# A change to a kernel

A Trainium2 kernel in Tile. Each change is traced through the code before it is run; then its result is given, and at the end why.

## The inputs

From the reference program:

~~~python
D_MODEL = 1024
BATCH = 1
SEQ = 256
DEPTH = 1
HEAD_DIM = 64
MEM_LEN = 256
NORM_EPS = 1e-6
NEG = -1e30
SCALE = HEAD_DIM ** -0.5
A_HEADS = 4
A_CONFIGS = ((128, 1), (512, 4), (2048, 16))
B_HEADS = 4
SB_BLOCK = 128
C_HEADS = 4
C_KV_HEADS = 2
C_WINDOW = 128
D_HEADS = 4
MOBA_BLOCK = 256
MOBA_TOPK = 3
MOBA_QCHUNK = 16
BAND_BLOCK = 128
REL_BUCKETS = 32
REL_MAX_DIST = 2048
A_BIAS_LO = 0
C_BIAS_LO = A_HEADS
D_BIAS_LO = A_HEADS + C_HEADS
REL_HEADS = A_HEADS + C_HEADS + D_HEADS
X_HEADS = 4
X_HEAD_DIM = 64
X_W = X_HEADS * X_HEAD_DIM
X_SCALE = X_HEAD_DIM ** -0.5
D_FF = 4 * D_MODEL
A_W = A_HEADS * HEAD_DIM
B_W = B_HEADS * HEAD_DIM
C_QW = C_HEADS * HEAD_DIM
C_KVW = C_KV_HEADS * HEAD_DIM
D_W = D_HEADS * HEAD_DIM
IN_WIDTH = 3 * A_W + 3 * B_W + C_QW + 2 * C_KVW + 3 * D_W
MIX_WIDTH = A_W + B_W + C_QW + D_W
kernel_name = "hybrid_dilated_stickbreak_swa_moba_block"
_drawn_inputs = setup_inputs
def setup_inputs(seed: int = 0) -> dict:
    key = jax.random.key(seed)
    ks = jax.random.split(key, 17)
    f32 = jnp.float32
    def nrm(k, shape, scale):
        return jax.random.normal(k, shape, f32) * scale
    def gain(k, shape):
        return 1.0 + 0.02 * jax.random.normal(k, shape, f32)
    return {
        "x": nrm(ks[0], (BATCH, SEQ, D_MODEL), 1.0),
        "mem": nrm(ks[1], (BATCH, MEM_LEN, D_MODEL), 1.0),
        "rel_table": nrm(ks[2], (REL_BUCKETS, REL_HEADS), 0.5),
        "g_mix": gain(ks[3], (DEPTH, D_MODEL)),
        "w_in": nrm(ks[4], (DEPTH, D_MODEL, IN_WIDTH), D_MODEL ** -0.5),
        "g_group": gain(ks[5], (DEPTH, MIX_WIDTH)),
        "sinks": nrm(ks[6], (DEPTH, C_HEADS), 0.5),
        "w_out": nrm(ks[7], (DEPTH, MIX_WIDTH, D_MODEL), MIX_WIDTH ** -0.5),
        "g_cross": gain(ks[8], (DEPTH, D_MODEL)),
        "g_mem": gain(ks[9], (DEPTH, D_MODEL)),
        "w_xq": nrm(ks[10], (DEPTH, D_MODEL, X_W), D_MODEL ** -0.5),
        "w_xkv": nrm(ks[11], (DEPTH, D_MODEL, 2 * X_W), D_MODEL ** -0.5),
        "w_xo": nrm(ks[12], (DEPTH, X_W, D_MODEL), X_W ** -0.5),
        "g_mlp": gain(ks[13], (DEPTH, D_MODEL)),
        "w_up": nrm(ks[14], (DEPTH, D_MODEL, D_FF), D_MODEL ** -0.5),
        "w_down": nrm(ks[15], (DEPTH, D_FF, D_MODEL), D_FF ** -0.5),
        "g_final": gain(ks[16], (D_MODEL,)),
    }
def setup_inputs(seed=0):
    import zlib
    import numpy as np
    out = dict(_drawn_inputs(seed))
    spreads = {}
    factors = {'g_group': 3.573,
     'sinks': 8.0,
     'g_cross': 8.0,
     'g_mem': 8.0,
     'g_mlp': 9.764,
     'g_final': 8.136}
    for name, (base, spread) in spreads.items():
        noise = np.random.default_rng([zlib.crc32(name.encode()), seed]).standard_normal(out[name].shape)
        drawn = base * np.exp(spread * noise) if base else spread * noise
        out[name] = __import__('jax').numpy.asarray(drawn.astype(out[name].dtype))
    for name, factor in factors.items():
        out[name] = (out[name] * factor).astype(out[name].dtype)
    return out
~~~

## The kernel

This version passes the check below.

~~~python
import math
from contextlib import ExitStack
import numpy as np
import concourse.bass as bass
import concourse.tile as tile
from concourse import mybir
from concourse.masks import make_identity
from concourse._compat import with_exitstack
F32 = mybir.dt.float32
F32R = mybir.dt.float32r
BF16 = mybir.dt.bfloat16
AF = mybir.ActivationFunctionType
ALU = mybir.AluOpType
PSUM = bass.MemoryType.PSUM
P = 128
S = 256
D = 1024
KB = D // P
FF = 4096
E = 64
EPS = 1e-6
RAW = 4
SPL = 15
MLP_RANK = 20.0
LEAD = 0.6
NPRE = 1
WARM = 30
FRONT = 20.0
EARLY = 1.0
NUDGE = 0.5
LAST = 2
SPLIT = 640
LASTC = 768
BIG = 1e30
KINDS = "FSSSMSSSSMSSSSFF"
STRIP = 384
NROW = 13
def _constants():
    d = np.arange(STRIP) - 127
    n = np.maximum(d, 0)
    nf = np.maximum(n, 1).astype(np.float32)
    large = 16 + (np.log(nf / np.float32(16)) / np.float32(math.log(2048 / 16)) * np.float32(16)).astype(np.int32)
    bucket = np.where(n < 16, n, np.minimum(large, 31))
    onehot = np.zeros((32, STRIP), np.float32)
    cols = np.arange(STRIP)[d >= 0]
    onehot[bucket[cols], cols] = -1.0
    cnt = ((d >= 0) & (d <= 128)).astype(np.int64) + ((d >= 0) & (d % 4 == 0)) + ((d >= 0) & (d % 16 == 0))
    mask = np.zeros((NROW, STRIP), np.float32)
    mask[0:4] = np.where(cnt > 0, -np.log(np.maximum(cnt, 1)), BIG)
    mask[4:8] = np.where((d >= 0) & (d < 128), 0.0, BIG)
    mask[8:12] = np.where(d >= 0, 0.0, BIG)
    mask[12] = np.where(d > 0, 0.0, BIG)
    return onehot, mask
class Buf:
    def __init__(self, plan, pool, shape, dtype, tag, bufs=1):
        self.pool, self.shape, self.dtype, self.tag, self.bufs = pool, list(shape), dtype, tag, bufs
        self.real = None
        self.parts = {}
        self.left = 0
        self.slot = None
        self.seq = plan.made.get(tag, 0)
        plan.made[tag] = self.seq + 1
        plan.slots.setdefault(tag, [0.0] * bufs)
    @property
    def t(self):
        if self.real is None:
            self.real = self.pool.tile(self.shape, self.dtype, tag=self.tag, name=f"{self.tag}_{self.seq}", bufs=self.bufs)
        return self.real
    def __getitem__(self, idx):
        return self.t[idx]
class Plan:
    CROSS = 0.2
    FIFO = ("raw", "w")
    DMA = 0.95
    FIRST = {"DMA": 1.7, "PE": 1.1, "ACT": 0.6, "DVE": 0.6, "POOL": 0.6}
    REFILL = 1.1
    SLACK = {"DVE": 0.3, "ACT": 0.4, "PE": 0.15}
    IDLE = 50.0
    def __init__(self):
        self.ops, self.made, self.slots = [], {}, {}
        self.fixed, self.boost, self.nudge = None, 0.0, 0.0
    def add(self, eng, cost, fn, r=(), w=(), alt=None):
        op = {"i": len(self.ops), "eng": eng, "cost": cost, "fn": fn, "pre": set(), "suc": [], "fixed": self.fixed, "boost": self.boost, "nudge": self.nudge, "alt": alt, "bufs": []}
        for keys, writes in ((r, False), (w, True)):
            for key in keys:
                buf, part = key if isinstance(key, tuple) else (key, None)
                if buf not in op["bufs"]:
                    op["bufs"].append(buf)
                for p, (last, readers) in buf.parts.items():
                    if part is None or p is None or p == part:
                        if last is not None:
                            op["pre"].add(last)
                        if writes:
                            op["pre"].update(readers)
        for keys, writes in ((r, False), (w, True)):
            for key in keys:
                buf, part = key if isinstance(key, tuple) else (key, None)
                if writes:
                    if part is None:
                        buf.parts.clear()
                    buf.parts[part] = (op["i"], [])
                else:
                    buf.parts.setdefault(part, (None, []))[1].append(op["i"])
        op["pre"].discard(op["i"])
        for buf in op["bufs"]:
            buf.left += 1
        for p in op["pre"]:
            self.ops[p]["suc"].append(op["i"])
        self.ops.append(op)
        return op
    def gap(self, a, eng):
        if a["eng"] == "DMA":
            return self.DMA
        return 0.0 if a["eng"] == eng else self.CROSS
    def arrange(self):
        ops = self.ops
        for op in reversed(ops):
            op["level"] = op["cost"] + op["boost"] + max((self.gap(op, ops[s]["eng"]) + ops[s]["level"] for s in op["suc"]), default=0)
        for op in ops:
            op["rank"] = 1e6 if op["eng"] == "DMA" else (op["level"] if op["fixed"] is None else op["fixed"]) + op["nudge"]
        free = dict(self.FIRST)
        able = {eng: [] for eng in free}
        wait = {op["i"]: len(op["pre"]) for op in ops}
        nexts = {tag: 0 for tag in self.made}
        order = []
        def enable(op):
            for eng in [op["eng"]] + ([op["alt"][0]] if op["alt"] else []):
                able[eng].append(op)
        def price(op, eng):
            return op["cost"] if eng == op["eng"] else op["alt"][1]
        def start(op, eng):
            at = free[eng]
            for p in op["pre"]:
                at = max(at, ops[p]["end"] + self.gap(ops[p], eng))
            taken = {}
            for buf in op["bufs"]:
                if buf.slot is None:
                    slots, n = sorted(self.slots[buf.tag]), taken.get(buf.tag, 0)
                    taken[buf.tag] = n + 1
                    if len(slots) <= n or buf.tag in self.FIFO and nexts[buf.tag] + n != buf.seq:
                        return None
                    at = max(at, slots[n] + (self.REFILL if eng == "DMA" and slots[n] else 0.0))
            return at
        for op in ops:
            if not op["pre"]:
                enable(op)
        while len(order) < len(ops):
            best = None
            for eng, cand in able.items():
                found = [(at, op) for op in cand for at in (start(op, eng),) if at is not None]
                if found:
                    t = min(at for at, _ in found)
                    slack = self.SLACK.get(eng, 1e-9)
                    at, op = max((x for x in found if x[0] <= t + slack),
                                 key=lambda x: (x[1]["rank"] - self.IDLE * (x[0] - t), -x[1]["i"]))
                    if best is None or (at, at + price(op, eng)) < best[:2]:
                        best = (at, at + price(op, eng), eng, op)
            assert best is not None, [o["eng"] for c in able.values() for o in c]
            at, end, eng, op = best
            for cand in able.values():
                if op in cand:
                    cand.remove(op)
            free[eng] = end
            op["at"], op["end"] = at, end
            if eng != op["eng"]:
                op["eng"], op["cost"], op["fn"] = op["alt"]
            order.append(op)
            for buf in op["bufs"]:
                if buf.slot is None:
                    buf.slot = True
                    self.slots[buf.tag].remove(min(self.slots[buf.tag]))
                    nexts[buf.tag] += 1
                buf.left -= 1
                if not buf.left:
                    self.slots[buf.tag].append(end + self.CROSS)
            for s in op["suc"]:
                wait[s] -= 1
                if not wait[s]:
                    enable(ops[s])
        return sorted(order, key=lambda op: op["at"])
    def issue(self):
        for op in self.arrange():
            if op["fn"] is not None:
                op["fn"]()
@with_exitstack
def trunk(ctx: ExitStack, tc: tile.TileContext, a: dict, out: bass.AP):
    nc = tc.nc
    ET = mybir.EngineType
    ctx.enter_context(tc.manual_schedule(engines={ET.PE, ET.Activation, ET.DVE, ET.Pool, ET.SP}))
    sb = ctx.enter_context(tc.tile_pool(name="sb", bufs=1))
    ps = ctx.enter_context(tc.tile_pool(name="ps", bufs=1, space=PSUM))
    dram = ctx.enter_context(tc.tile_pool(name="dram", bufs=1, space=bass.MemoryType.DRAM))
    plan = Plan()
    def buf(tag, shape, dtype=F32, bufs=1, pool=sb):
        return Buf(plan, pool, shape, dtype, tag, bufs)
    def pst(n=1):
        return buf("ps", [P, 512], F32, 4, ps)
    def acct():
        return buf("acc", [P, 512], F32, 4, ps)
    def act(n, fn, r, w, aps=0):
        plan.add("ACT", 0.02 + n * 0.00093 + 0.1 * aps, fn, r, w)
    def dve(n, fn, r, w, rate=1.05):
        plan.add("DVE", 0.065 + n * rate * 1e-3, fn, r, w)
    def copy(n, out_, in_, r, w):
        plan.add("DVE", 0.065 + n * 1.05e-3, lambda: nc.vector.tensor_copy(out_(), in_()), r, w,
                 ("ACT", 0.02 + n * 0.00093, lambda: nc.scalar.activation(out_(), in_(), AF.Copy)))
    def pool(cost, fn, r, w):
        plan.add("POOL", cost, fn, r, w)
    def pe(cost, fn, r, w):
        plan.add("PE", cost, fn, r, w)
    def dma(nbytes, fn, r, w):
        plan.add("DMA", max(0.06, nbytes / 360e3), fn, r, w)
    def dma_late(nbytes, fn, r, w):
        plan.add("POOL", 1.0, fn, r, w)
        plan.add("DMA", max(0.06, nbytes / 360e3), None, [], w)
    def row(ap, p=P):
        return bass.AP(tensor=ap.tensor, offset=ap.offset, ap=[[0, p], [1, ap.shape[-1]]])
    def tsl(t):
        return slice(t * P, (t + 1) * P)
    def nsl(n):
        return slice(n * 512, (n + 1) * 512)
    act(1300, lambda: nc.scalar.preload_act_table_set("natural_log_exp_and_others"), [], [])
    w_in, w_out = a["w_in"][0], a["w_out"][0]
    w_xq, w_xkv, w_xo = a["w_xq"][0], a["w_xkv"][0], a["w_xo"][0]
    w_up, w_down = a["w_up"][0], a["w_down"][0]
    def cols(w, c0, n=256):
        return w.rearrange("(kb p) c -> p kb c", p=P)[:, :, c0:c0 + n]
    def rows(w, r0, n=256):
        return w[r0:r0 + n, :].rearrange("(rb p) c -> p rb c", p=P)
    units = {}
    for i, n in enumerate(("aq", "ak", "av", "bq", "bk", "bv", "cq", "ckv", "dq", "dk", "dv")):
        units[n] = cols(w_in, 256 * i)
    for i in range(4):
        units["out", i] = rows(w_out, 256 * i)
    units["xk"], units["xv"], units["xq"], units["xo"] = cols(w_xkv, 0), cols(w_xkv, 256), cols(w_xq, 0), rows(w_xo, 0)
    for i in range(16):
        units["up", i], units["down", i] = cols(w_up, 256 * i), rows(w_down, 256 * i)
    parts = {}
    def load(u, *which):
        n, c = units[u].shape[1] // 2, units[u].shape[2]
        got = parts.setdefault(u, ([], n))[0]
        for part in which or range(2):
            raw = buf("raw", [P, n, c], F32, RAW)
            hi, lo = buf("w", [P, n, c], F32R, SPL), buf("w", [P, n, c], F32R, SPL)
            dma(n * c * 512, lambda raw=raw, part=part: nc.sync.dma_start(raw.t, units[u][:, part * n:(part + 1) * n]), [], [raw])
            if u == "cq":
                def view(z, r):
                    return z.t[:, :, tsl(r)].rearrange("p k (g e) -> p k g e", g=2)
                def src(z, r):
                    return z.t.rearrange("p k (g r e) -> p k r g e", g=2, r=2)[:, :, r]
                for r in range(2):
                    act(512, lambda raw=raw, hi=hi, r=r: nc.scalar.activation(view(hi, r), src(raw, r), AF.Copy),
                        [raw], [(hi, r)])
                    dve(512, lambda raw=raw, hi=hi, lo=lo, r=r: nc.vector.tensor_sub(
                        view(lo, r), src(raw, r), view(hi, r).bitcast(F32)), [raw, (hi, r)], [(lo, r)])
            else:
                act(1024, lambda raw=raw, hi=hi: nc.scalar.activation(hi.t, raw.t, AF.Copy), [raw], [hi])
                dve(1024, lambda raw=raw, hi=hi, lo=lo: nc.vector.tensor_sub(lo.t, raw.t, hi.t.bitcast(F32)), [raw, hi], [lo])
            got.append((hi, lo))
    def wt(u, k):
        got, n = parts[u]
        return got[k // n], k % n
    xt = []
    for t in range(2):
        xt.append(buf(f"x{t}", [P, D]))
    def load_x(t):
        dma(P * D * 4, lambda: nc.sync.dma_start(xt[t].t, a["x"][0, tsl(t), :]), [], [xt[t]])
    GN = ("g_mix", "g_cross", "g_mem", "g_mlp")
    grow = [buf("grow0", [KB, P]), buf("grow1", [3 * KB, P])]
    def load_gain(i, eng):
        j = max(i - 1, 0) * KB
        dma(4096, lambda: eng.dma_start(
            grow[i > 0].t[j:j + KB, :], a[GN[i]][0].rearrange("(k p) -> k p", p=P)), [], [(grow[i > 0], i)])
    load_x(0)
    load_gain(0, nc.scalar)
    load("av", 0)
    load_x(1)
    load("av", 1)
    ident, mhalf, warm = buf("ident", [P, P]), buf("mhalf", [P, 1]), buf("warm", [P, 512], BF16)
    pool(0.5, lambda: make_identity(nc, ident.t), [], [ident])
    pool(0.05, lambda: nc.gpsimd.memset(mhalf.t, -0.5), [], [mhalf])
    dve(512, lambda: nc.vector.memset(warm.t, 0.0), [], [warm])
    onehot, rel, smask = buf("q", [32, STRIP], F32, 2), buf("rel", [32, NROW]), buf("k", [NROW, STRIP], F32, 2)
    sink, nsink = buf("sink", [P, 4]), buf("nsink", [P, 4])
    pool(0.05, lambda: nc.gpsimd.memset(rel.t, 0.0), [], [rel])
    dma_late(40000, lambda: nc.gpsimd.dma_start(onehot.t, a["onehot"]), [], [onehot])
    dma_late(20000, lambda: nc.gpsimd.dma_start(rel[:, 0:12], a["rel_table"]), [], [rel])
    dma_late(20000, lambda: nc.gpsimd.dma_start(smask.t, a["smask"]), [], [smask])
    dma_late(20000, lambda: nc.gpsimd.dma_start(sink.t, row(a["sinks"])), [], [sink])
    load("aq")
    for i in range(1, 4):
        load_gain(i, nc.sync)
    vx = buf("vx", [P, 2, 4, E + 1])
    pool(0.1, lambda: nc.gpsimd.memset(vx[:, :, :, E:E + 1], 1.0), [], [(vx, 0), (vx, 1)])
    def warm_up(n):
        wps = acct()
        plan.fixed = -1.0
        for _ in range(n):
            pe(0.11, lambda: nc.tensor.matmul(wps[:, 0:P], warm[:, 0:P], warm[:, 0:P], start=True, stop=True), [warm], [wps])
        plan.fixed = None
    warm_up(WARM)
    gT = [buf("gT0", [P, 1, KB]), buf("gT1", [P, 3, KB])]
    def gains_T(i):
        n = grow[i].shape[0]
        gps = pst()
        pe(0.1, lambda: nc.tensor.transpose(gps[:, 0:n], grow[i].t, ident[0:n, 0:n]), [grow[i], ident], [gps])
        act(n, lambda: nc.scalar.activation(gT[i].t.rearrange("p g k -> p (g k)"), gps[:, 0:n], AF.Copy), [gps], [gT[i]])
    gains_T(0)
    def rstd_of(ssq, n):
        v, r = buf("var", [P, 1], F32, 4), buf("rstd", [P, 1], F32, 16)
        dve(1, lambda: nc.vector.tensor_scalar(v.t, ssq.t, 1.0 / n, EPS, op0=ALU.mult, op1=ALU.add), [ssq], [v])
        pool(0.5, lambda: nc.gpsimd.tensor_tensor(r.t, v.t, mhalf.t, op=ALU.pow), [v, mhalf], [r])
        return r
    def rstd_row(src, view, n):
        sq, ssq = buf("sq", [P, D], BF16, 1), buf("ssq", [P, 1], F32, 4)
        act(n, lambda: nc.scalar.activation(sq[:, 0:n], view(), AF.Square, accum_out=ssq.t), [src], [sq, ssq], 1)
        return rstd_of(ssq, n)
    def pair(tag, n, bufs):
        return tuple(buf(tag + x, [P, n, S], F32R, bufs) for x in ("hi", "lo"))
    def split_to(hl, key, sl, src, view, n):
        hi, lo = hl
        act(n, lambda: nc.scalar.activation(hi.t[sl], view(), AF.Copy), [src], [(hi, key)])
        dve(n, lambda: nc.vector.tensor_sub(lo.t[sl], view(), hi.t[sl].bitcast(F32)), [src, (hi, key)], [(lo, key)])
    def transpose(dst, src, view, n, keys):
        def go():
            for k in range(n):
                nc.tensor.transpose(dst[:, tsl(k)], view()[:, tsl(k)], ident.t)
        pe(0.109 * n, go, [ident] + keys, [dst])
    def gained_T(x, g, hl, t):
        tmp = buf("tmp", [P, KB, P], F32, 3)
        for n in range(2):
            ks = slice(4 * n, 4 * n + 4)
            pt = pst()
            transpose(pt, x, lambda n=n: x[:, nsl(n)], 4, [(x, n)])
            dve(512, lambda ks=ks, pt=pt: nc.vector.tensor_tensor(
                tmp[:, ks, :], pt.t.rearrange("p (k t) -> p k t", k=4), gT[g > 0][:, max(g - 1, 0), ks, None].to_broadcast([P, 4, P]),
                op=ALU.mult), [pt, gT[g > 0]], [(tmp, n)])
            split_to(hl, (t, n), (slice(None), ks, tsl(t)), (tmp, n), lambda ks=ks: tmp[:, ks, :], 512)
    def mm3(dst, l, r, start, stop):
        (lh, ll), (rh, rl) = l, r
        nc.tensor.matmul(dst, lh, rh, start=start, stop=False)
        nc.tensor.matmul(dst, lh, rl, start=False, stop=False)
        nc.tensor.matmul(dst, ll, rh, start=False, stop=stop)
    def both(hl, *idx):
        return tuple(z.t[idx] for z in hl)
    ALL = slice(None)
    def proj_T(dst, view, u, i, hT, price=0.327):
        for k in range(KB):
            w, j = wt(u, k)
            pe(price, lambda w=w, j=j, k=k: mm3(view(), both(w, ALL, j, tsl(i)), both(hT, ALL, k, ALL), k == 0, k == KB - 1),
               [*w] + [(z, (t, k // 4)) for z in hT for t in range(2)], [dst])
    def proj(dst, view, u, hT, t):
        for k in range(KB):
            w, j = wt(u, k)
            pe(0.327, lambda w=w, j=j, k=k: mm3(view(), both(hT, ALL, k, tsl(t)), both(w, ALL, j), k == 0, k == KB - 1),
               [*w] + [(z, (t, k // 4)) for z in hT], [dst])
    h1 = pair("hT", KB, 2)
    r1 = []
    for t in range(2):
        gained_T(xt[t], 0, h1, t)
        r1.append(rstd_row(xt[t], lambda t=t: xt[t].t, D))
    rq, rk = buf("rq", [P, S]), buf("rk", [P, S])
    pr = pst()
    def spread():
        for t in range(2):
            nc.tensor.transpose(pr[:, tsl(t)], r1[t].t.to_broadcast([P, P]), ident.t)
    pe(0.22, spread, [*r1, ident], [pr])
    act(256, lambda: nc.scalar.activation(rk.t, pr[:, 0:S], AF.Copy), [pr], [rk])
    act(256, lambda: nc.scalar.activation(rq.t, pr[:, 0:S], AF.Copy, scale=-0.125), [pr], [rq])
    bias = {gi: buf("w", [P, 4, S], F32, SPL) for gi in (0, 2, 3)}
    bias[1] = buf("past", [P, 1, S])
    dve(4, lambda: nc.vector.tensor_scalar(nsink.t, sink.t, -1.0, None, op0=ALU.mult), [sink], [nsink])
    pst0 = pst()
    dstrip = buf("dstrip", [NROW, STRIP], pool=dram)
    pe(0.65, lambda: nc.tensor.matmul(pst0[:NROW, :STRIP], rel.t, onehot.t, start=True, stop=True), [rel, onehot], [pst0])
    dve(STRIP, lambda: nc.vector.tensor_add(smask.t, pst0[:NROW, :STRIP], smask.t), [pst0, smask], [smask])
    dma_late(20000, lambda: nc.gpsimd.dma_start(dstrip.t, smask.t), [smask], [dstrip])
    def project(gi):
        n = "abcd"[gi]
        q, k = buf("q", [P, 2, S], F32, 2), buf("k", [P, 2, S], F32, 2)
        names = (n + "q", n + "k" if gi != 2 else "ckv")
        v = buf("v4", [P, 2, 4, E + 1], F32, 2) if gi != 2 else buf("v2", [P, 2, 2, E + 1])
        pool(0.1, lambda: nc.gpsimd.memset(v[:, :, :, E:E + 1], 1.0), [], [(v, 0), (v, 1)])
        def values():
            if gi:
                load(n + "v")
            for t in range(2):
                pv = acct()
                if gi:
                    proj(pv, lambda pv=pv: pv[:, 0:256], n + "v", h1, t)
                else:
                    for half in range(2):
                        for p in ((0, 0), (1, 0), (0, 1)):
                            for kk in range(4 * half, 4 * half + 4):
                                w, j = wt("av", kk)
                                pe(0.109, lambda p=p, kk=kk, w=w, j=j, t=t, pv=pv: nc.tensor.matmul(
                                    pv[:, 0:256], h1[p[0]][:, kk, tsl(t)], w[p[1]][:, j], start=kk == 0 and p == (0, 0),
                                    stop=kk == KB - 1 and p == (0, 1)), [w[p[1]], (h1[p[0]], (t, half))], [pv])
                act(256, lambda t=t, pv=pv: nc.scalar.activation(
                    v[:, t, :, 0:E], pv[:, 0:256].rearrange("p (h e) -> p h e", h=4), AF.Copy, scale=r1[t].t),
                    [pv, r1[t]], [(v, t)], 1)
        if gi == 0:
            values()
        for u, z, r in zip(names, (q, k), (rq, rk)):
            if u != "aq":
                load(u)
            acc = acct()
            for i in range(2):
                proj_T(acc, lambda acc=acc, i=i: acc[:, i * S:(i + 1) * S], u, i, h1)
            dve(512, lambda z=z, r=r, acc=acc: nc.vector.tensor_tensor(
                z.t, acc.t.rearrange("p (i t) -> p i t", i=2), r[:, None, :].to_broadcast([P, 2, S]), op=ALU.mult),
                [acc, r], [z])
        if gi == 2:
            pt = pst()
            transpose(pt, k, lambda: k[:, 1, :], 2, [k])
            for t in range(2):
                act(128, lambda t=t: nc.scalar.activation(
                    v[:, t, :, 0:E], pt[:, tsl(t)].rearrange("p (g e) -> p g e", g=2), AF.Copy), [pt], [(v, t)])
        elif gi:
            values()
        return q, k, v
    def own(h):
        return h // 2, h // 2, h % 2
    def grouped(h):
        return h % 2, 0, h // 2
    def transpose_probs(w, t):
        res = []
        for g in range(t + 1):
            pt, sT = pst(), buf("pT", [P, 4, P], F32, 3)
            heads = range(4) if t == 0 else (2 * g, 2 * g + 1)
            def go(pt=pt, heads=heads):
                for i, (h, j) in enumerate((h, j) for h in heads for j in range(t + 1)):
                    nc.tensor.transpose(pt[:, tsl(i)], w[:, h, tsl(j)], ident.t)
            pe(0.436, go, [ident] + [(w, h) for h in heads], [pt])
            copy(512, lambda sT=sT: sT.t, lambda pt=pt: pt.t.rearrange("p (i t) -> p i t", i=4), [pt], [sT])
            for i in range(len(heads)):
                res.append([(sT, i * (t + 1) + j) for j in range(t + 1)])
        return res
    def weigh(pT, v, kv, vkeys):
        py = pst()
        def view():
            return py[:, 0:4 * (E + 1)].rearrange("p (h e) -> p h e", h=4)
        for h in range(4):
            def go(h=h):
                for j, (z, i) in enumerate(pT[h]):
                    nc.tensor.matmul(view()[:, h, :], z[:, i, :], v[:, j, kv(h), :], start=j == 0, stop=j == len(pT[h]) - 1)
            pe(0.205 * len(pT[h]), go, [z for z, _ in pT[h]] + vkeys, [py])
        return py, view
    def divided(py, view, extra=None):
        y, rd = buf("y", [P, 4, E], F32, 2), buf("rd", [P, 4], F32, 4)
        if extra is None:
            dve(30, lambda: nc.vector.reciprocal(rd.t, view()[:, :, E]), [py], [rd])
        else:
            dve(4, lambda: nc.vector.tensor_add(extra.t, view()[:, :, E], extra.t), [py, extra], [extra])
            dve(30, lambda: nc.vector.reciprocal(rd.t, extra.t), [extra], [rd])
        dve(256, lambda: nc.vector.tensor_tensor(y.t, view()[:, :, 0:E], rd[:, :, None].to_broadcast([P, 4, E]), op=ALU.mult),
            [py, rd], [y])
        return y
    def flat(y):
        return y.t.rearrange("p h e -> p (h e)")
    def rows_of(half):
        return slice(half * E, half * E + E)
    def stack_k(k, view, n):
        ks = buf("ks", [P, 4, S], F32R, 1)
        for half in range(2):
            own, other, at = rows_of(half), rows_of(1 - half), slice(half, 2 * n, 2)
            act(n * S, lambda own=own, at=at: nc.scalar.activation(ks[own, at, :], view()[own, 0:n, :], AF.Copy), [k], [(ks, half)])
            dve(n * S, lambda own=own, other=other, at=at: nc.vector.tensor_sub(
                ks[other, at, :], view()[own, 0:n, :], ks[own, at, :].bitcast(F32)), [k, (ks, half)], [(ks, half)])
        return ks
    def stack_q(q, view):
        qs, ql = buf("qs", [P, 4, P], F32R, 1), lows[len(turns) % 2]
        turns.append(ql)
        for half in range(2):
            own, other, at = rows_of(half), rows_of(1 - half), slice(half, 4, 2)
            for r in (own, other):
                act(256, lambda r=r, own=own, at=at: nc.scalar.activation(qs[r, at, :], view()[own], AF.Copy), [q], [(qs, half)])
            dve(256, lambda own=own, at=at: nc.vector.tensor_sub(
                ql[own, at, :], view()[own], qs[own, at, :].bitcast(F32)), [q, (qs, half)], [(ql, half)])
        return qs, ql
    def stacked(dst, q, i, ks, j):
        qs, ql = q
        nc.tensor.matmul(dst, qs[:, i, :], ks[:, j, :], start=True, stop=False)
        nc.tensor.matmul(dst, ql[:, i, :], ks[:, j, :], start=False, stop=True)
    lows, turns = [buf(f"ql{i}", [P, 4, P], F32R) for i in range(2)], []
    for z in lows:
        pool(0.6, lambda z=z: nc.gpsimd.memset(z.t.bitcast(F32), 0.0), [], [z])
    g_group = buf("w", [P, D], F32, SPL)
    def attend(gi, t, q, k, v, yT):
        place = grouped if gi == 2 else own
        n = (t + 1) * P
        pz = [pst(), pst()]
        def zv(half, slot):
            return pz[half][:, slot * n:(slot + 1) * n]
        if t:
            ks, qs = stack_k(k, lambda: k.t, 1 if gi == 2 else 2), stack_q(q, lambda: q[:, :, tsl(1)])
            for half in range(2):
                def go(half=half):
                    for h in range(4):
                        qi, ki, hf = place(h)
                        if hf == half:
                            stacked(zv(half, qi), qs, 2 * qi + half, ks, 2 * ki + half)
                pe(0.436, go, [*qs, ks], [pz[half]])
        else:
            def go():
                for i in range(2):
                    for h in range(4):
                        qi, ki, half = place(h)
                        if qi == i:
                            hs = slice(half * E, half * E + E)
                            nc.tensor.matmul(zv(half, qi), q[hs, qi, tsl(t)], k[hs, ki, 0:n], start=True, stop=True)
            pe(0.872, go, [q, k], pz)
        w = buf("w4", [P, 4, n], F32, 2) if t else buf("w2", [P, 4, n], F32, 2)
        extra = None
        if gi == 1:
            c = buf("w4", [P, 4, n], F32, 2) if t else buf("w2", [P, 4, n], F32, 2)
            def mask():
                return bias[1][:, 0, 0:n][:, None, ::-1].to_broadcast([P, 2, n])
            for half in range(2):
                hk = [half, half + 2]
                wk, ck = [(w, h) for h in hk], [(c, h) for h in hk]
                def wh(half=half):
                    return w[:, half::2]
                def ch(half=half):
                    return c[:, half::2]
                dve(2 * n, lambda half=half, wh=wh: nc.vector.tensor_tensor(
                    wh(), pz[half][:, 0:2 * n].rearrange("p (i s) -> p i s", i=2), mask(), op=ALU.add), [pz[half], bias[gi]], wk)
                dve(2 * n, lambda wh=wh, ch=ch: nc.vector.tensor_scalar(ch(), wh(), -30.0, None, op0=ALU.max), wk, ck, 0.53)
                act(2 * n, lambda ch=ch: nc.scalar.activation(ch(), ch(), AF.Exp, scale=-1.0), ck, ck)
                act(2 * n, lambda ch=ch: nc.scalar.activation(ch(), ch(), AF.Ln, bias=1.0), ck, ck)
                dve(2 * n, lambda wh=wh, ch=ch: nc.vector.scalar_tensor_tensor(
                    ch(), wh(), -1.0, ch(), op0=ALU.mult, op1=ALU.max), wk + ck, ck)
                for h in hk:
                    dve(n, lambda h=h: nc.vector.tensor_tensor_scan(
                        c[:, h, ::-1], c[:, h, ::-1], c[:, h, ::-1], 0.0, op0=ALU.add, op1=ALU.bypass), [(c, h)], [(c, h)], 2.08)
                dve(2 * n, lambda wh=wh, ch=ch: nc.vector.tensor_tensor(ch(), wh(), ch(), op=ALU.add), wk + ck, ck)
                act(2 * n, lambda wh=wh, ch=ch: nc.scalar.activation(wh(), ch(), AF.Exp, scale=-1.0), ck, wk)
        else:
            nm = buf("nm", [P, 4], F32, 4)
            for h in range(4):
                qi, _, half = place(h)
                dve(n, lambda h=h, qi=qi, half=half: nc.vector.tensor_tensor_reduce(
                    out=w[:, h, :], in0=zv(half, qi), in1=bias[gi][:, h, 0:n][:, ::-1], op0=ALU.add, op1=ALU.min,
                    scale=1.0, scalar=nsink[:, h:h + 1] if gi == 2 else 3.0e38, accum_out=nm[:, h:h + 1]),
                    [pz[half], bias[gi]] + ([nsink] if gi == 2 else []), [(w, h), (nm, h)])
                act(n, lambda h=h: nc.scalar.activation(w[:, h, :], w[:, h, :], AF.Exp, bias=nm[:, h:h + 1], scale=-1.0),
                    [(w, h), (nm, h)], [(w, h)], 1)
            if gi == 2:
                extra = buf("extra", [P, 4], F32, 2)
                dve(4, lambda: nc.vector.tensor_add(extra.t, nm.t, sink.t), [nm, sink], [extra])
                act(4, lambda: nc.scalar.activation(extra.t, extra.t, AF.Exp), [extra], [extra])
        pT = transpose_probs(w, t)
        py, view = weigh(pT, v, (lambda h: h // 2) if gi == 2 else (lambda h: h), [(v, j) for j in range(t + 1)])
        if gi == 1:
            y = buf("y", [P, 4, E], F32, 2)
            copy(256, lambda: y.t, lambda: view()[:, :, 0:E], [py], [y])
        else:
            y = divided(py, view, extra)
        r = rstd_row(y, lambda: flat(y), 256)
        yn = buf("yn", [P, 256], F32, 2)
        dve(256, lambda: nc.vector.scalar_tensor_tensor(
            yn.t, flat(y), r.t, g_group[:, gi * 256:(gi + 1) * 256], op0=ALU.mult, op1=ALU.mult), [y, r, g_group], [yn])
        plan.boost = FRONT * (gi == 0) + EARLY * (1 - t)
        rows_T(yn, lambda: yn.t, yT, t)
        plan.boost = 0.0
    def rows_T(z, view, hl, t):
        pt = pst()
        transpose(pt, z, view, 2, [z])
        split_to(hl, t, (ALL, ALL, tsl(t)), pt, lambda: pt[:, 0:256].rearrange("p (k t) -> p k t", k=2), 256)
    def rows_mm(acc, hl, u, t, c0, c1, first, last):
        for j in range(2):
            w, k = wt(u, j)
            pe(0.65 * (c1 - c0) / 512, lambda w=w, k=k, j=j: mm3(
                acc[:, 0:c1 - c0], both(hl, ALL, j, tsl(t)), both(w, ALL, k, slice(c0, c1)), first and j == 0, last and j == 1),
               [*w] + [(z, t) for z in hl], [acc])
    yT = []
    qkv = project(0)
    gains_T(1)
    def toeplitz(gi, r0, n):
        def go():
            src = dstrip.t
            nc.gpsimd.dma_start(bias[gi].t, bass.AP(tensor=src.tensor, offset=src.offset + r0 * STRIP,
                                                    ap=[[1, P], [STRIP, n], [1, S]]))
        dma_late(n * P * S * 4, go, [dstrip], [bias[gi]])
    toeplitz(0, 0, 4)
    toeplitz(1, 12, 1)
    dma(P * D * 4, lambda: nc.sync.dma_start(g_group.t, row(a["g_group"])), [], [g_group])
    for gi in range(4):
        nxt = project(gi + 1) if gi < 3 else None
        if gi in (1, 2):
            toeplitz(gi + 1, 4 * gi, 4)
        if gi == 1:
            mem = [buf("tmp", [P, D], F32, 3) for _ in range(2)]
            for t in range(2):
                dma(P * D * 4, lambda t=t: nc.sync.dma_start(mem[t].t, a["mem"][0, tsl(t), :]), [], [mem[t]])
        yT.append(pair("yT", 2, 5))
        for t in range(2):
            attend(gi, t, *qkv, yT[gi])
        qkv = nxt
    mT = pair("hT", KB, 2)
    for t in range(2):
        r = rstd_row(mem[t], lambda t=t: mem[t].t, D)
        dve(1024, lambda t=t, r=r: nc.vector.tensor_scalar(mem[t].t, mem[t].t, r.t, None, op0=ALU.mult), [mem[t], r], [mem[t]], 0.53)
        gained_T(mem[t], 2, mT, t)
    pacc = [[acct() for n in range(2)] for t in range(2)]
    for gi in range(4):
        load(("out", gi))
    for u in ("xk", "xq", "xv", "xo"):
        load(u)
    for gi in range(4):
        for t in range(2):
            for n in range(2):
                rows_mm(pacc[t][n], yT[gi], ("out", gi), t, 512 * n, 512 * n + 512, gi == 0, gi == 3)
    pk = pst()
    for i in range(2):
        proj_T(pk, lambda i=i: pk[:, i * S:(i + 1) * S], "xk", i, mT)
    kx = stack_k(pk, lambda: pk.t.rearrange("p (i t) -> p i t", i=2), 2)
    for t in range(2):
        pv = pst()
        proj(pv, lambda pv=pv: pv[:, 0:256], "xv", mT, t)
        act(256, lambda t=t, pv=pv: nc.scalar.activation(
            vx[:, t, :, 0:E], pv[:, 0:256].rearrange("p (h e) -> p h e", h=4), AF.Copy), [pv], [(vx, t)])
    def residual(acc, t, r=None):
        for n in range(2):
            dve(512, lambda n=n: nc.vector.tensor_add(xt[t][:, nsl(n)], acc[n].t, xt[t][:, nsl(n)]), [acc[n], (xt[t], n)], [(xt[t], n)])
    h2, oT = pair("hT", KB, 2), pair("yT", 2, 5)
    h3 = pair("hT", KB, 2)
    r3 = []
    for t in range(2):
        plan.nudge = NUDGE * (1 - t)
        residual(pacc[t], t)
        gained_T(xt[t], 1, h2, t)
        r2, rs = rstd_row(xt[t], lambda t=t: xt[t].t, D), buf("rs", [P, 1], F32, 2)
        pool(0.1, lambda r2=r2, rs=rs: nc.gpsimd.tensor_scalar(rs.t, r2.t, -0.125, None, op0=ALU.mult), [r2], [rs])
        pq = pst()
        proj(pq, lambda pq=pq: pq[:, 0:256], "xq", h2, t)
        q2 = buf("yn", [P, 256], F32, 2)
        act(256, lambda q2=q2, pq=pq, rs=rs: nc.scalar.activation(q2.t, pq[:, 0:256], AF.Copy, scale=rs.t), [pq, rs], [q2], 1)
        pt = pst()
        transpose(pt, q2, lambda q2=q2: q2.t, 2, [q2])
        qs = stack_q(pt, lambda pt=pt: pt[:, 0:256].rearrange("p (i t) -> p i t", i=2))
        w, nm = buf("w4", [P, 4, S], F32, 2), buf("nm", [P, 4], F32, 4)
        pzs = [pst(), pst()]
        for half in range(2):
            def go(half=half, pzs=pzs, qs=qs):
                for g in range(2):
                    stacked(pzs[half][:, g * S:(g + 1) * S], qs, 2 * g + half, kx, 2 * g + half)
            pe(0.436, go, [*qs, kx], [pzs[half]])
        for half, pz in enumerate(pzs):
            dve(512, lambda half=half, pz=pz, nm=nm: nc.vector.tensor_reduce(
                nm[:, half::2], pz.t.rearrange("p (g s) -> p g s", g=2), axis=mybir.AxisListType.X, op=ALU.min),
                [pz], [(nm, half), (nm, half + 2)])
            for g in range(2):
                h = 2 * g + half
                act(256, lambda h=h, g=g, pz=pz, w=w, nm=nm: nc.scalar.activation(
                    w[:, h, :], pz[:, g * S:(g + 1) * S], AF.Exp, bias=nm[:, h:h + 1], scale=-1.0), [pz, (nm, h)], [(w, h)], 1)
        pT = transpose_probs(w, 1)
        py, view = weigh(pT, vx, lambda h: h, [(vx, 0), (vx, 1)])
        o = divided(py, view)
        rows_T(o, lambda o=o: flat(o), oT, t)
        acc = [acct(), acct()]
        for n in range(2):
            rows_mm(acc[n], oT, "xo", t, 512 * n, 512 * n + 512, True, True)
        residual(acc, t)
        plan.boost = LEAD * (1 - t)
        gained_T(xt[t], 3, h3, t)
        plan.boost = 0.0
        r = rstd_row(xt[t], lambda t=t: xt[t].t, D)
        plan.nudge = 0.0
        r3.append(buf("r3", [P, 1], F32, 2))
        pool(0.1, lambda t=t, r=r: nc.gpsimd.tensor_tensor(r3[t].t, r.t, r.t, op=ALU.mult), [r], [r3[t]])
    plan.fixed = MLP_RANK
    g_final = buf("w", [P, D], F32, SPL)
    dma(P * D * 4, lambda: nc.sync.dma_start(g_final.t, row(a["g_final"])), [], [g_final])
    def up_rows(i, hid, t):
        pu = pst()
        proj(pu, lambda: pu[:, 0:256], ("up", i), h3, t)
        r = buf("yn", [P, 256], F32, 2)
        act(256, lambda: nc.scalar.activation(r.t, pu[:, 0:256], AF.Relu), [pu], [r])
        dve(256, lambda: nc.vector.tensor_mul(r.t, r.t, r.t), [r], [r])
        rows_T(r, lambda: r.t, hid, t)
    def up(i, hid):
        pu, r = pst(), buf("q", [P, 2, S], F32, 2)
        for j in range(2):
            proj_T(pu, lambda j=j: pu[:, j * S:(j + 1) * S], ("up", i), j, h3, 0.355)
        act(512, lambda: nc.scalar.activation(r.t, pu.t.rearrange("p (i t) -> p i t", i=2), AF.Relu), [pu], [r])
        dve(512, lambda: nc.vector.tensor_mul(r.t, r.t, r.t), [r], [r])
        hi, lo = hid
        act(512, lambda: nc.scalar.activation(hi.t, r.t, AF.Copy), [r], [hi])
        dve(512, lambda: nc.vector.tensor_sub(lo.t, r.t, hi.t.bitcast(F32)), [r, hi], [lo])
    p = {}
    for n in (2, 3, 4, 5):
        p[n] = acct()
    for n in (1, 6, 7):
        p[n] = pst()
    mixed = [i for i in range(16) if KINDS[i] in "SM"]
    final = [i for i in range(16) if KINDS[i] == "F"]
    begun, left, right = set(), {}, {}
    over = {n: [i for i in mixed if KINDS[i] == "S" or n in (2, 3, 4, 5)][-1] if n in (1, 5, 6, 7) else -1 for n in p}
    def load_s(i):
        raw = buf(("hThi", "hTlo")[len(right) % 2], [P, 4, 512], F32, 2)
        u = units["down", i]
        for j in range(2):
            dma(P * D * 4, lambda j=j: nc.sync.dma_start(
                raw[:, 2 * j:2 * j + 2].rearrange("p n c -> p (n c)"), u[:, j]), [oT[1]], [(raw, j)])
        s, z = buf("tmp", [P, 2, 512], F32, 3), buf("tmp", [P, 2, 512], F32, 3)
        def split(n, tags, key, view):
            hi, lo = (buf(tag, [P, n, 512], F32R, bufs) for tag, bufs in tags)
            act(512 * n, lambda: nc.scalar.activation(hi.t, view(), AF.Copy), [key], [hi])
            dve(512 * n, lambda: nc.vector.tensor_sub(lo.t, view(), hi.t.bitcast(F32)), [key, hi], [lo])
            return hi, lo
        w2 = (("w", SPL), ("w", SPL))
        b00 = split(1, (("pT", 3), ("w2", 2)), (raw, 0), lambda: raw[:, 0:1])
        b1 = split(2, w2, (raw, 1), lambda: raw[:, 2:4])
        dve(1024, lambda: nc.vector.tensor_sub(s.t, raw[:, 1:2].to_broadcast([P, 2, 512]), raw[:, 0:4:3]), [raw], [s])
        t13 = split(2, w2, s, lambda: s.t)
        dve(512, lambda: nc.vector.tensor_sub(z[:, 0], raw[:, 3], s[:, 0]), [(raw, 1), s], [(z, 0)])
        dve(512, lambda: nc.vector.tensor_sub(z[:, 1], raw[:, 2], z[:, 0]), [(raw, 1), (z, 0)], [(z, 1)])
        t24 = split(2, w2, z, lambda: z.t)
        right[i] = {1: (b00, 0), 2: (b1, 0), 3: (b1, 1), 5: (t13, 0), 7: (t13, 1), 6: (t24, 0), 4: (t24, 1)}
    def up_s(i):
        pu, z = pst(), buf("w4", [P, 8, P], F32, 2)
        for j in range(2):
            proj_T(pu, lambda j=j: pu[:, j * S:(j + 1) * S], ("up", i), j, h3, 0.355)
        base = lambda: z[:, 0:4].rearrange("p i t -> p (i t)")
        act(512, lambda: nc.scalar.activation(base(), pu.t, AF.Relu), [pu], [(z, 0)])
        act(512, lambda: nc.scalar.activation(base(), base(), AF.Square), [(z, 0)], [(z, 0)])
        b = tuple(buf("yT" + x, [P, 4, P], F32R, 5) for x in ("hi", "lo"))
        act(512, lambda: nc.scalar.activation(b[0].t, z[:, 0:4], AF.Copy), [(z, 0)], [b[0]])
        dve(512, lambda: nc.vector.tensor_sub(b[1].t, z[:, 0:4], b[0].t.bitcast(F32)), [(z, 0), b[0]], [b[1]])
        if KINDS[i] == "S":
            m = 4
            dve(128, lambda: nc.vector.tensor_add(z[:, 4], z[:, 1], z[:, 3]), [(z, 0)], [(z, 1)])
            dve(256, lambda: nc.vector.tensor_sub(z[:, 5:7], z[:, 1:5:3], z[:, 0:1].to_broadcast([P, 2, P])), [(z, 0), (z, 1)], [(z, 2)])
            dve(128, lambda: nc.vector.tensor_sub(z[:, 7], z[:, 2], z[:, 6]), [(z, 0), (z, 2)], [(z, 3)])
        else:
            m = 2
            dve(256, lambda: nc.vector.tensor_sub(z[:, 4:6], z[:, 0:4:2], z[:, 1:4:2]), [(z, 0)], [(z, 1)])
        c = tuple(buf("yT" + x, [P, m, P], F32R, 5) for x in ("hi", "lo"))
        act(128 * m, lambda: nc.scalar.activation(c[0].t, z[:, 4:4 + m], AF.Copy), [(z, 1), (z, 2), (z, 3)][:m - 1], [c[0]])
        dve(128 * m, lambda: nc.vector.tensor_sub(c[1].t, z[:, 4:4 + m], c[0].t.bitcast(F32)),
            [(z, 1), (z, 2), (z, 3)][:m - 1] + [c[0]], [c[1]])
        left[i] = b, c
    def into(i, n, hl, at, wr, cs):
        first, last = n not in begun, over[n] == i
        begun.add(n)
        pe(0.70, lambda: mm3(p[n].t, both(hl, ALL, at), tuple(cs(x.t) for x in wr), first, last), [*hl, *wr], [p[n]])
    def down_s(i):
        b, c = left[i]
        for n, hl, at in ((1, b, 0), (2, b, 2), (3, c, 3), (5, c, 0), (7, c, 1), (6, c, 2), (4, b, 3)):
            wr, k = right[i][n]
            into(i, n, hl, at, wr, lambda x, k=k: x[:, k])
    def down_m(i):
        b, c = left[i]
        for j in range(2):
            w, k = wt(("down", i), j)
            for n, hl, at, half in ((2, b, 2 * j, 0), (4, b, 2 * j + 1, 0), (3, c, j, 1), (5, b, 2 * j + 1, 1)):
                into(i, n, hl, at, w, lambda x, k=k, half=half: x[:, k, nsl(half)])
    def gather():
        c1, u2, u3, u4, u5 = (buf(tag, [P, 512], F32, n) for tag, n in (("q", 2), ("k", 2), ("q", 2), ("k", 2), ("pT", 3)))
        act(512, lambda: nc.scalar.activation(c1.t, p[1].t, AF.Copy), [p[1]], [c1])
        for o, l, r in ((u2, p[6], c1), (u3, p[7], u2), (u4, p[5], u2), (u5, p[5], u3)):
            dve(512, lambda o=o, l=l, r=r: nc.vector.tensor_add(o.t, l.t, r.t), [l, r], [o])
        for t, n, u in ((0, 0, c1), (0, 1, u4), (1, 0, u3), (1, 1, u5)):
            dve(512, lambda t=t, n=n, u=u: nc.vector.scalar_tensor_tensor(
                xt[t][:, nsl(n)], u.t, r3[t].t, xt[t][:, nsl(n)], op0=ALU.mult, op1=ALU.add), [u, r3[t], (xt[t], n)], [(xt[t], n)])
    hid = {}
    for i in range(NPRE):
        load(("up", i))
        hid[i] = pair("yT", 2, 5)
    for t in range(2):
        for i in range(NPRE):
            up_rows(i, hid[i], t)
    for i in range(NPRE, 16):
        load(("up", i))
        if KINDS[i] == "F":
            hid[i] = pair("yT", 2, 5)
            up(i, hid[i])
        else:
            up_s(i)
        if i > NPRE:
            k = i - 1
            if KINDS[k] == "S":
                load_s(k)
                down_s(k)
            elif KINDS[k] == "M":
                load(("down", k))
                down_m(k)
            if k == mixed[-1]:
                gather()
                pieces = [[(p[2], 0, 512), (p[3], 512, D)], [(p[4], 0, 512), (acct(), 512, LASTC), (pst(), LASTC, D)]]
    for f, i in enumerate(final):
        load(("down", i))
        if f < len(final) - LAST:
            for t in range(2):
                for acc, c0, c1 in pieces[t]:
                    rows_mm(acc, hid[i], ("down", i), t, c0, c1, f == 0 and t == 1 and c0 > 0, False)
    for t in range(2):
        o, x = buf("tmp", [P, KB, P], F32, 3), xt[t]
        ssq, pre, var = buf("ssq3", [P, 4], F32, 2), buf("ssq", [P, 1], F32, 4), buf("var", [P, 1], F32, 4)
        sq, r = buf("sq", [P, D], BF16, 1), buf("rstd", [P, 1], F32, 16)
        for c, (acc, c0, c1) in enumerate(pieces[t]):
            cs, n = slice(c0, c1), c0 // 512
            for i in final[-LAST:]:
                rows_mm(acc, hid[i], ("down", i), t, c0, c1, False, i == final[-1])
            def ov(cs=cs, o=o):
                return o.t.rearrange("p k t -> p (k t)")[:, cs]
            dve(c1 - c0, lambda acc=acc, t=t, x=x, cs=cs, c0=c0, c1=c1: nc.vector.scalar_tensor_tensor(
                x[:, cs], acc[:, 0:c1 - c0], r3[t].t, x[:, cs], op0=ALU.mult, op1=ALU.add),
                [acc, r3[t], (x, n)], [(x, c0)])
            if c1 == D and t == 1:
                dve(c1 - c0, lambda x=x, cs=cs, c=c, sq=sq, ssq=ssq: nc.vector.tensor_tensor_reduce(
                    out=sq[:, cs], in0=x[:, cs], in1=x[:, cs], op0=ALU.mult, op1=ALU.add, scale=1.0, scalar=0.0,
                    accum_out=ssq[:, c:c + 1]), [(x, c0)], [sq, (ssq, c)])
            else:
                act(c1 - c0, lambda x=x, cs=cs, c=c, sq=sq, ssq=ssq: nc.scalar.activation(
                    sq[:, cs], x[:, cs], AF.Square, accum_out=ssq[:, c:c + 1]), [(x, c0)], [sq, (ssq, c)], 1)
            if c1 < D:
                if c == 0:
                    dve(1, lambda ssq=ssq, pre=pre: nc.vector.tensor_scalar(
                        pre.t, ssq[:, 0:1], 1.0 / D, EPS, op0=ALU.mult, op1=ALU.add), [(ssq, 0)], [pre])
                else:
                    dve(1, lambda ssq=ssq, pre=pre, c=c: nc.vector.scalar_tensor_tensor(
                        pre.t, ssq[:, c:c + 1], 1.0 / D, pre.t, op0=ALU.mult, op1=ALU.add), [(ssq, c), pre], [pre])
            else:
                dve(1, lambda ssq=ssq, pre=pre, c=c, var=var: nc.vector.scalar_tensor_tensor(
                    var.t, ssq[:, c:c + 1], 1.0 / D, pre.t, op0=ALU.mult, op1=ALU.add), [(ssq, c), pre], [var])
                pool(0.5, lambda var=var, r=r: nc.gpsimd.tensor_tensor(r.t, var.t, mhalf.t, op=ALU.pow), [var, mhalf], [r])
            plan.nudge = -1.0
            dve(c1 - c0, lambda cs=cs, x=x, ov=ov: nc.vector.tensor_mul(ov(), x[:, cs], g_final[:, cs]),
                [(x, c0), g_final], [(o, n)])
            plan.nudge = 0.0
        def ov(c0, c1, o=o):
            return o.t.rearrange("p k t -> p (k t)")[:, c0:c1]
        dve(SPLIT, lambda ov=ov, r=r: nc.vector.tensor_scalar(ov(0, SPLIT), ov(0, SPLIT), r.t, None, op0=ALU.mult),
            [(o, 0), (o, 1), r], [(o, 2)], 0.53)
        act(D - SPLIT, lambda ov=ov, r=r: nc.scalar.activation(ov(SPLIT, D), ov(SPLIT, D), AF.Copy, scale=r.t),
            [(o, 0), (o, 1), r], [(o, 3)], 1)
        for c, (c0, c1) in enumerate(((0, SPLIT), (SPLIT, D))):
            dma(P * 4 * (c1 - c0), lambda t=t, ov=ov, c0=c0, c1=c1: nc.sync.dma_start(out[0, tsl(t), c0:c1], ov(c0, c1)),
                [(o, 2 + c)], [])
    plan.issue()
_INS = ["x", "mem", "rel_table", "g_mix", "w_in", "g_group", "sinks", "w_out", "g_cross", "g_mem",
        "w_xq", "w_xkv", "w_xo", "g_mlp", "w_up", "w_down", "g_final"]
def kernel(**inputs):
    import concourse.bacc as _bacc
    from concourse.bass_utils import run_bass_kernel_spmd as _run
    nc = _bacc.Bacc("TRN2", target_bir_lowering=False, num_devices=1)
    host = {n: np.ascontiguousarray(np.asarray(inputs[n])) for n in _INS}
    host["onehot"], host["smask"] = _constants()
    arrays, args = {}, {}
    for n, v in host.items():
        arrays[f"in_{n}_dram"] = v
        args[n] = nc.dram_tensor(f"in_{n}_dram", v.shape, mybir.dt.from_np(v.dtype), kind="ExternalInput").ap()
    out = nc.dram_tensor("out_0_dram", (1, S, D), F32, kind="ExternalOutput").ap()
    with tile.TileContext(nc) as tc:
        trunk(tc, args, out)
    r = _run(nc, [arrays], core_ids=[0])
    return r.results[0]["out_0_dram"]
~~~

## The check

Each version is built for the chip and then run in the instruction-level simulator with its race detector on. The run must end, and the outputs must be finite and agree with the reference within bounds. A version can fail by a data race, a semaphore race, a deadlock, NaN or inf, wrong values, a read of memory that it has not written, or a refusal by the build. The simulator fills memory that was never written with NaN and refuses most reads of bytes that still belong to an earlier tile. Tile gives a tile its slot at its first write; tiles of one tag take their slots in the order in which the code first writes them, while other ready work may be reordered; a deadlock over slots is found when the kernel is built.

## Change 1, to the kernel above

~~~diff
--- before.py
+++ after.py
@@ -32,7 +32,7 @@
 SPLIT = 640
 LASTC = 768
 BIG = 1e30
-KINDS = "FSSSMSSSSMSSSSFF"
+KINDS = "FSSSSSSSSSSSSSSF"
 STRIP = 384
 NROW = 13
 def _constants():
@@ -306,10 +306,12 @@
         pe(0.1, lambda: nc.tensor.transpose(gps[:, 0:n], grow[i].t, ident[0:n, 0:n]), [grow[i], ident], [gps])
         act(n, lambda: nc.scalar.activation(gT[i].t.rearrange("p g k -> p (g k)"), gps[:, 0:n], AF.Copy), [gps], [gT[i]])
     gains_T(0)
+    last = []
     def rstd_of(ssq, n):
         v, r = buf("var", [P, 1], F32, 4), buf("rstd", [P, 1], F32, 16)
         dve(1, lambda: nc.vector.tensor_scalar(v.t, ssq.t, 1.0 / n, EPS, op0=ALU.mult, op1=ALU.add), [ssq], [v])
         pool(0.5, lambda: nc.gpsimd.tensor_tensor(r.t, v.t, mhalf.t, op=ALU.pow), [v, mhalf], [r])
+        last.append(v)
         return r
     def rstd_row(src, view, n):
         sq, ssq = buf("sq", [P, D], BF16, 1), buf("ssq", [P, 1], F32, 4)
@@ -373,7 +375,7 @@
     pst0 = pst()
     dstrip = buf("dstrip", [NROW, STRIP], pool=dram)
     pe(0.65, lambda: nc.tensor.matmul(pst0[:NROW, :STRIP], rel.t, onehot.t, start=True, stop=True), [rel, onehot], [pst0])
-    dve(STRIP, lambda: nc.vector.tensor_add(smask.t, pst0[:NROW, :STRIP], smask.t), [pst0, smask], [smask])
+    dve(STRIP, lambda: nc.vector.tensor_add(smask.t, pst0[:NROW, :STRIP], smask.t), [pst0, smask, last[-1]], [smask])
     dma_late(20000, lambda: nc.gpsimd.dma_start(dstrip.t, smask.t), [smask], [dstrip])
     def project(gi):
         n = "abcd"[gi]
@@ -794,7 +796,7 @@
         if f < len(final) - LAST:
             for t in range(2):
                 for acc, c0, c1 in pieces[t]:
-                    rows_mm(acc, hid[i], ("down", i), t, c0, c1, f == 0 and t == 1 and c0 > 0, False)
+                    rows_mm(acc, hid[i], ("down", i), t, c0, c1, f == 0 and acc not in p.values(), False)
     for t in range(2):
         o, x = buf("tmp", [P, KB, P], F32, 3), xt[t]
         ssq, pre, var = buf("ssq3", [P, 4], F32, 2), buf("ssq", [P, 1], F32, 4), buf("var", [P, 1], F32, 4)
@@ -802,7 +804,7 @@
         for c, (acc, c0, c1) in enumerate(pieces[t]):
             cs, n = slice(c0, c1), c0 // 512
             for i in final[-LAST:]:
-                rows_mm(acc, hid[i], ("down", i), t, c0, c1, False, i == final[-1])
+                rows_mm(acc, hid[i], ("down", i), t, c0, c1, i == final[0] and acc not in p.values(), i == final[-1])
             def ov(cs=cs, o=o):
                 return o.t.rearrange("p k t -> p (k t)")[:, cs]
             dve(c1 - c0, lambda acc=acc, t=t, x=x, cs=cs, c0=c0, c1=c1: nc.vector.scalar_tensor_tensor(
~~~

### Trace

1. Hunks in order.
   - `KINDS` becomes F, fourteen S, F. It steers tags `w`, `yThi/lo`, `w4`, `tmp`, `hThi/lo` and banks `p[1..7]`.
   - `last = []` collects each `v` (tag `var`) in `rstd_of`.
   - The `smask` add gains the read key `last[-1]`.
   - The start flag in the middle `rows_mm` loop becomes `f == 0 and acc not in p.values()`.
   - The start flag in the last `rows_mm` loop becomes `i == final[0] and acc not in p.values()`.

2. Lists. The string has 1+14+1 = 16 letters, so `KINDS[i]` is valid for i up to 15. `final` = [0, 15] and `mixed` = 1..14. `len(final) - LAST` = 0, so `f < 0` is never true and the middle `rows_mm` never runs. `final[-2:]` = [0, 15] covers both F units, so neither is lost or counted twice.

3. Does every bank start exactly once? `into` sets `first = n not in begun`. At i = 1 `down_s` touches 1, 2, 3, 5, 7, 6, 4 and starts each once. `pieces` holds p2, p3, p4 plus a fresh `acct()` and a fresh `pst()`. `Buf` defines no `__eq__`, so `in` compares identity: p2, p3 and p4 give False and keep accumulating. The fresh two get True at i = 0, and `first and j == 0` narrows it to one matmul; within `mm3` only the first product takes `start`. Units 0 (j = 1) and 15 accumulate. Without this edit the fresh banks would have had no start, since the middle loop is empty.

4. Does every bank stop? `over` for 1, 5, 6, 7 is 14, the last S. For 2, 3, 4 it is -1, and those close at `i == final[-1]` = 15 in `rows_mm`. `gather` reads p1, p5, p6, p7 only, all closed at 14.

5. Is `gather` reached, with M gone? At i = 15, k = 14 equals `mixed[-1]`; `load_s(14)`, `down_s(14)`, `gather()` and `pieces` run there. The recombination is u4 = p5+u2, u5 = p5+u3, with p2, p3, p4 added per piece. The M units fed p5 and p3 as an extra pair on the same identity; dropping them only removes terms. Units 4 and 9 now contribute through the seven S products, each operand hi/lo split, so rounding rises slightly from twelve S units to fourteen.

6. Slots of `yT` (5). `hid[0]` takes one and lives to the end. On a middle trip, i = 8: `left[7]` 2, `left[8]` 2, `hid[0]` 1 = 5. `down_s(7)` needs nothing further from `yT`, so two return. At i = 15: `hid[0]`, `hid[15]`, `left[14]` 2 = 4. No cycle follows.

7. Slots of `w` (15, FIFO). On an S trip: `g_final` 1, next up 4, `load_s` 6 = 11, with the following up making 15. At the end: `g_final` 1, up15 4, S14 6, down0 4 = 15. Down15 then waits for up15 or S14 to finish, and neither needs down15.

8. `load_s` alternates `hThi`/`hTlo` by `len(right) % 2`: 14 units, seven each, with `h3` in the other slot of each tag. Each raw is freed after its subs.

9. PSUM. `acc`: p2..p5 fill four, and the fresh `acct()` takes p5's after `gather`. `ps`: p1, p6, p7 plus one working bank; the fresh `pst()` follows. The working bank suffices for `up(15)`, which uses only `pu`. In `gather`, c1 and u3 need both `q` slots while `up(15)` uses one for `r`; `r` is freed by its own split, independent of u3.

10. `last[-1]` in the add. At that point `rstd_of` has run for t = 0 and 1, so `last[-1]` is x1's `v`, written before as a whole-buffer key. The lambda does not touch `v`; this only orders the plan and holds one of four `var` slots longer. Is it a cycle? `bias[0]`, `bias[2]`, `bias[3]` sit ahead of `ak` in the `w` FIFO and wait on `dstrip`, hence on the add, hence on `v`. `v` comes from Square of x1, from `load_x(1)`: no `w` slot is needed. Closed.

11. Does `last` collide? `rows_mm` and `into` bind their own local `last`; no statement rebinds it in `trunk`.

12. Forecast: no fault found. The riskiest new access is the fresh `pst()`/`acct()` first written from unit 0 in the tail, closed by `i == final[0] and acc not in p.values()`. The remaining doubts are slot order in the greedy plan and the small rounding growth; a pass is expected.

Verdict before the run: it passes the check (chance of passing: 84 in 100).

### Result

The version passed the check.

## Why change 1 passed

A near version read memory that it had not written, or went out of bounds:

~~~text
RuntimeError: Attempt to read data for psum tensor acc_27_4038 (id: 134) accessed memory that's potentially conflicting with
  - acc_26_2402 (line 67, id: 117)
~~~

From that version to this one:

~~~diff
--- before.py
+++ after.py
@@ -797,5 +797,5 @@
             for t in range(2):
                 for acc, c0, c1 in pieces[t]:
-                    rows_mm(acc, hid[i], ("down", i), t, c0, c1, f == 0 and t == 1 and c0 > 0, False)
+                    rows_mm(acc, hid[i], ("down", i), t, c0, c1, f == 0 and acc not in p.values(), False)
     for t in range(2):
         o, x = buf("tmp", [P, KB, P], F32, 3), xt[t]
@@ -805,5 +805,5 @@
             cs, n = slice(c0, c1), c0 // 512
             for i in final[-LAST:]:
-                rows_mm(acc, hid[i], ("down", i), t, c0, c1, False, i == final[-1])
+                rows_mm(acc, hid[i], ("down", i), t, c0, c1, i == final[0] and acc not in p.values(), i == final[-1])
             def ov(cs=cs, o=o):
                 return o.t.rearrange("p k t -> p (k t)")[:, cs]
~~~

The easiest place to break is the pair of fresh banks in `pieces`, `acct()` and `pst()`. With `KINDS` holding F only at units 0 and 15, `final` is [0, 15] and `len(final) - LAST` is 0, so the guarded `rows_mm` in the loop over `final` never runs. The first write to those banks comes in the last loop, from unit 0. There `i == final[0] and acc not in p.values()` gives start once per fresh bank, and keeps p2, p3 and p4 accumulating onto what `into` began.

The near version passes plain `False` there. By the code's order, `acc` tile 26 is p[5] and tile 27 is the fresh `acct()`. The message names exactly these: the read of `acc_27_4038` meets bytes of `acc_26_2402`, because a matmul without start reads its destination where the bit is set. The fresh `pst()` has the same omission; the message does not name it.

The deciding rule stands in the Trainium skill's PSUM page: a group's first matmul that does not set the flag adds onto whatever lies where the bit is set. On a chip the near version would likely add stale p[5] sums; not run.

The trace in hindsight. Step 3 decided it, and the near run confirms its "Without this edit the fresh banks would have had no start". Step 9's guess that the fresh `acct()` takes p5's slot agrees with the message.

Step 5 is false in two places. "from twelve S units to fourteen": the old string has 3 + 4 + 4 = 11 S; units 4, 9 and 14 changed. "The M units fed p5 and p3 as an extra pair": `down_m` feeds p2, p4, p3 and p5 for each j. Neither touches the outcome.

The other counts hold: 15 `w` slots, 5 `yT`, 14 `load_s` calls. The pass settles the doubts in step 12 over slot order and rounding for this run.

To carry over. When a change to a unit list empties an earlier accumulation loop, find which matmul now writes each fresh PSUM bank first and check that it alone carries start, while banks already begun do not.
